# A change to a kernel

A Trainium2 kernel in Tile for eight cores. Each change is traced through the code before it is run; then its result is given, and at the end why.

## The reference

~~~python
import jax, jax.numpy as jnp
from jax import lax
import numpy as np
D_MODEL = 1024
BATCH = 1
SEQ = 2048
DEPTH = 1
HG_HEADS = 8
HG_DK = 128
HG_DV = D_MODEL // HG_HEADS
HG_CHUNK = 64
RET_HEADS = 8
RET_DV = D_MODEL // RET_HEADS
RET_DK = RET_DV // 2
RET_CHUNK = 128
ROPE_BASE = 10000.0
EPS = 1e-6
HG_Q = HG_HEADS * HG_DK
HG_V = HG_HEADS * HG_DV
RET_Q = RET_HEADS * RET_DK
RET_V = RET_HEADS * RET_DV
SPLITS = [HG_Q, HG_Q, HG_V, HG_V, RET_Q, RET_Q, RET_V, RET_V, D_MODEL, D_MODEL]
D_IN = sum(SPLITS)
kernel_name = "hybrid_hgrn2_retention_gated_block"
def rms_norm(x, g):
    xf = x.astype(jnp.float32)
    y = xf * lax.rsqrt(jnp.mean(xf * xf, axis=-1, keepdims=True) + EPS)
    return (y * g.astype(jnp.float32)).astype(x.dtype)
def head_rms_norm(o, g):
    H, d = o.shape[-2], o.shape[-1]
    y = o * lax.rsqrt(jnp.mean(o * o, axis=-1, keepdims=True) + EPS)
    y = y * g.astype(jnp.float32).reshape(H, d)
    return y.reshape(o.shape[0], o.shape[1], H * d)
def rotary(t, pos):
    dk = t.shape[-1]
    inv_freq = 1.0 / (ROPE_BASE ** jnp.linspace(0.0, 1.0, dk // 2, dtype=jnp.float32))
    ang = pos.astype(jnp.float32)[:, None] * inv_freq[None, :]
    cos = jnp.cos(ang)[None, :, None, :]
    sin = jnp.sin(ang)[None, :, None, :]
    t1, t2 = t[..., : dk // 2], t[..., dk // 2:]
    return jnp.concatenate([t1 * cos - t2 * sin, t1 * sin + t2 * cos], axis=-1)
def hgrn2_chunkwise(q, fpre, v, lb):
    B, L, H, dk = q.shape
    dv = v.shape[-1]
    C = HG_CHUNK
    N = L // C
    q = jax.nn.silu(q)
    lbh = lb.astype(jnp.float32).reshape(H, dk)
    f = lbh + (1.0 - lbh) * jax.nn.sigmoid(fpre)
    k = 1.0 - f
    logf = jnp.log(f)
    def to_chunks(t):
        return t.reshape(B, N, C, H, t.shape[-1]).transpose(1, 0, 3, 2, 4)
    mask = jnp.tril(jnp.ones((C, C), dtype=bool))[:, :, None]
    def step(S, inp):
        qc, kc, lfc, vc = inp
        b = jnp.cumsum(lfc, axis=2)
        inter = jnp.einsum('bhtd,bhde->bhte', qc * jnp.exp(b), S)
        diff = b[:, :, :, None, :] - b[:, :, None, :, :]
        decay = jnp.exp(jnp.where(mask, diff, -jnp.inf))
        A = jnp.einsum('bhtsd,bhsd->bhts', qc[:, :, :, None, :] * decay, kc)
        intra = jnp.einsum('bhts,bhse->bhte', A, vc)
        b_last = b[:, :, -1:, :]
        S_new = jnp.exp(b_last[:, :, 0, :])[..., None] * S + jnp.einsum(
            'bhsd,bhse->bhde', kc * jnp.exp(b_last - b), vc)
        return S_new, inter + intra
    S0 = jnp.zeros((B, H, dk, dv), jnp.float32)
    _, o = lax.scan(step, S0, (to_chunks(q), to_chunks(k), to_chunks(logf), to_chunks(v)))
    return o.transpose(1, 0, 3, 2, 4).reshape(B, L, H, dv)
def retention_chunkwise(q, k, v):
    B, L, H, dk = q.shape
    dv = v.shape[-1]
    C = RET_CHUNK
    N = L // C
    log_gamma = jnp.log(1.0 - jnp.exp2(-5.0 - jnp.arange(H, dtype=jnp.float32)))
    k = k * (dk ** -0.5)
    qc = q.reshape(B, N, C, H, dk).transpose(0, 3, 1, 2, 4)
    kc = k.reshape(B, N, C, H, dk).transpose(0, 3, 1, 2, 4)
    vc = v.reshape(B, N, C, H, dv).transpose(0, 3, 1, 2, 4)
    idx = jnp.arange(C, dtype=jnp.float32)
    rel = idx[:, None] - idx[None, :]
    Dm = jnp.where(rel >= 0, jnp.exp(log_gamma[:, None, None] * jnp.maximum(rel, 0.0)), 0.0)
    scores = jnp.einsum('bhnid,bhnjd->bhnij', qc, kc) * Dm[:, None]
    intra = jnp.einsum('bhnij,bhnje->bhnie', scores, vc)
    zeta = jnp.exp(log_gamma[:, None] * (C - 1.0 - idx))
    chunk_state = jnp.einsum('bhnjd,bhnje->bhnde', kc * zeta[:, None, :, None], vc)
    chunk_decay = jnp.exp(log_gamma * C)[None, :, None, None]
    def step(R, s):
        return chunk_decay * R + s, R
    R0 = jnp.zeros((B, H, dk, dv), jnp.float32)
    _, R_prev = lax.scan(step, R0, chunk_state.transpose(2, 0, 1, 3, 4))
    R_prev = R_prev.transpose(1, 2, 0, 3, 4)
    xi = jnp.exp(log_gamma[:, None] * (idx + 1.0))
    cross = jnp.einsum('bhnid,bhnde->bhnie', qc * xi[:, None, :, None], R_prev)
    return (intra + cross).transpose(0, 2, 3, 1, 4).reshape(B, L, H, dv)
def setup_float32(seed: int = 0) -> dict:
    key = jax.random.key(0)
    ks = jax.random.split(key, 12)
    f32 = jnp.float32
    x = jax.random.normal(ks[0], (BATCH, SEQ, D_MODEL), f32)
    c = jax.random.normal(ks[1], (BATCH, D_MODEL), f32)
    norm_g = 1.0 + 0.05 * jax.random.normal(ks[2], (DEPTH, D_MODEL), f32)
    w_ada = 0.5 * D_MODEL ** -0.5 * jax.random.normal(ks[3], (DEPTH, D_MODEL, 3 * D_MODEL), f32)
    b_ada = 0.02 * jax.random.normal(ks[4], (DEPTH, 3 * D_MODEL), f32)
    w_in = D_MODEL ** -0.5 * jax.random.normal(ks[5], (DEPTH, D_MODEL, D_IN), f32)
    hg_lb_logits = 0.5 * jax.random.normal(ks[6], (DEPTH + 1, HG_Q), f32)
    hg_norm_g = 1.0 + 0.05 * jax.random.normal(ks[7], (DEPTH, HG_V), f32)
    ret_norm_g = 1.0 + 0.05 * jax.random.normal(ks[8], (DEPTH, RET_V), f32)
    w_out = D_MODEL ** -0.5 * jax.random.normal(ks[9], (DEPTH, D_MODEL, D_MODEL), f32)
    final_g = 1.0 + 0.05 * jax.random.normal(ks[10], (D_MODEL,), f32)
    return {"x": x, "c": c, "norm_g": norm_g, "w_ada": w_ada, "b_ada": b_ada,
            "w_in": w_in, "hg_lb_logits": hg_lb_logits, "hg_norm_g": hg_norm_g,
            "ret_norm_g": ret_norm_g, "w_out": w_out, "final_g": final_g}
def reference_float32(x, c, norm_g, w_ada, b_ada, w_in, hg_lb_logits, hg_norm_g, ret_norm_g, w_out, final_g):
    B, L, D = x.shape
    pos = jnp.arange(L, dtype=jnp.int32)
    lower_bounds = jnp.cumsum(jax.nn.softmax(hg_lb_logits.astype(jnp.float32), axis=0), axis=0)
    offsets = np.cumsum([0] + SPLITS)[1:-1].tolist()
    for layer in range(DEPTH):
        mod = jax.nn.silu(c) @ w_ada[layer] + b_ada[layer]
        shift, scale, gate = jnp.split(mod[:, None, :], 3, axis=-1)
        h = rms_norm(x, norm_g[layer]) * (1.0 + scale) + shift
        proj = h @ w_in[layer]
        (hq, hf, hi, hz, rq, rk, rv, rz, ga, gb) = jnp.split(proj, offsets, axis=-1)
        f32 = jnp.float32
        oA = hgrn2_chunkwise(hq.astype(f32).reshape(B, L, HG_HEADS, HG_DK),
                             hf.astype(f32).reshape(B, L, HG_HEADS, HG_DK),
                             hi.astype(f32).reshape(B, L, HG_HEADS, HG_DV),
                             lower_bounds[layer])
        uA = head_rms_norm(oA, hg_norm_g[layer]) * jax.nn.silu(hz.astype(f32))
        qB = rotary(rq.astype(f32).reshape(B, L, RET_HEADS, RET_DK), pos)
        kB = rotary(rk.astype(f32).reshape(B, L, RET_HEADS, RET_DK), pos)
        oB = retention_chunkwise(qB, kB, rv.astype(f32).reshape(B, L, RET_HEADS, RET_DV))
        uB = head_rms_norm(oB, ret_norm_g[layer]) * jax.nn.silu(rz.astype(f32))
        m = (jax.nn.sigmoid(ga.astype(f32)) * uA + jax.nn.sigmoid(gb.astype(f32)) * uB).astype(x.dtype)
        x = x + gate * (m @ w_out[layer])
    return rms_norm(x, final_g)
_drawn_inputs = setup_float32
def setup_float32(seed=0):
    import zlib
    import numpy as np
    out = dict(_drawn_inputs(seed))
    spreads = {}
    factors = {'norm_g': 4.096, 'b_ada': 3.833, 'hg_lb_logits': 8.0, 'hg_norm_g': 8.0, 'ret_norm_g': 8.0}
    for name, (base, spread) in spreads.items():
        noise = np.random.default_rng([zlib.crc32(name.encode()), seed]).standard_normal(out[name].shape)
        drawn = base * np.exp(spread * noise) if base else spread * noise
        out[name] = __import__('jax').numpy.asarray(drawn.astype(out[name].dtype))
    for name, factor in factors.items():
        out[name] = (out[name] * factor).astype(out[name].dtype)
    return out
def setup_inputs():
    return {k: jnp.asarray(v).astype(jnp.bfloat16) for k, v in setup_float32(0).items()}
def reference(**inputs):
    out = reference_float32(**{k: v.astype(jnp.float32) for k, v in inputs.items()})
    return jax.tree.map(lambda v: v.astype(jnp.bfloat16), out)
~~~

## The kernel

This version passes the check below.

~~~python
import numpy as np
import ml_dtypes
import concourse.bass as bass
from concourse import mybir
BF = mybir.dt.bfloat16
F32 = mybir.dt.float32
U16 = mybir.dt.uint16
A = mybir.AluOpType
AF = mybir.ActivationFunctionType
D, L, P = 1024, 2048, 128
NB, CB = 4, 4
EPS = 1e-6
GROUP = [list(range(8))]
LEVELS = (1, 2, 4, 8, 16, 32, 64)
def input_shard_spec():
    return {"c": (None, ("core_a", "core_b", "hbm")), "w_ada": (None, ("core_a", "core_b", "hbm"), None)}
def _tables():
    pos = np.arange(L, dtype=np.float64)
    inv = 1.0 / (10000.0 ** np.linspace(0.0, 1.0, 32))
    ang = pos[:, None] * inv[None, :]
    cs = np.stack([np.cos(ang), np.sin(ang)])
    cs = cs.reshape(2, 16, P, 32).transpose(2, 0, 1, 3)
    rot = np.zeros((8, P, 2, 16, 2, 32))
    gam = np.zeros((8, P, 1), np.float32)
    i = np.arange(P, dtype=np.float64)
    for h in range(8):
        g = 1.0 - 2.0 ** (-5.0 - h)
        rot[h, :, :, :, 0, :] = cs * (g ** (i + 1))[:, None, None, None]
        rot[h, :, :, :, 1, :] = cs * (g ** -(i + 1) * 64.0 ** -0.5)[:, None, None, None]
        gam[h] = g ** 128
    s = np.arange(P)[:, None]
    masks = np.zeros((P, 7 * 64 + P + P), np.uint16)
    for li, c in enumerate(LEVELS):
        t = np.array([u for u in range(P) if (u // c) % 2 == 1])[None, :]
        masks[:, li * 64:(li + 1) * 64] = (s // (2 * c) == t // (2 * c)) & ((s // c) % 2 == 0)
    masks[:, 448:448 + P] = np.eye(P)
    masks[:, 448 + P:] = s <= np.arange(P)[None, :]
    return (rot.reshape(8, P, 2048).astype(ml_dtypes.bfloat16), gam, masks,
            np.eye(P).astype(ml_dtypes.bfloat16))
def kernel(tc, ins, outs):
    nc = tc.nc
    ET = mybir.EngineType
    with tc.manual_schedule(engines={ET.PE, ET.DVE, ET.Activation, ET.Pool, ET.SP}):
        _kernel(tc, nc, ins, outs[0])
def _kernel(tc, nc, ins, out):
    V, S, G, T = nc.vector, nc.scalar, nc.gpsimd, nc.tensor
    rot_np, gam_np, mask_np, eye_np = _tables()
    rot_d = nc.inline_tensor(rot_np, name="rot_tab")
    gam_d = nc.inline_tensor(gam_np, name="gam_tab")
    mask_d = nc.inline_tensor(mask_np, name="mask_tab")
    eye_d = nc.inline_tensor(eye_np, name="eye_tab")
    with tc.sbuf_pool(name="const", bufs=1) as cp, \
            tc.sbuf_pool(name="work", bufs=2) as wp, \
            tc.psum_pool(name="psum", bufs=2) as pp:
        def ptile(tag, shape=(P, 512), dt=F32, bufs=2):
            return pp.tile(list(shape), dt, tag=tag, name=tag, bufs=bufs)
        def const(name, shape, dt=BF):
            return cp.tile(list(shape), dt, name=name)
        eye = const("eye", [P, P])
        rows = const("rows", [34, P])
        xt = [const(f"xt{j}", [P, D]) for j in range(2)]
        wada = const("wada", [P, 3 * D])
        W = const("W", [P, 8, 1152])
        wout = const("wout", [P, 8, D])
        rot = const("rot", [P, 2, 16, 64])
        gam = const("gam", [P, 1], F32)
        masks = const("masks", [P, 704], U16)
        gnrm = const("gnrm", [P, 2, P])
        fing = const("fing", [P, D])
        mhalf = const("mhalf", [P, 16], F32)
        ones = const("ones", [P, P])
        warm = const("warm", [P, 512])
        mall = const("mall", [P, 8, 16], F32)
        gall = const("gall", [P, 8, 8], F32)
        hTp = [const(f"hTp{j}", [P, 2, 8, 8, 64]) for j in range(2)]
        hT = [hTp[b // 2][:, b % 2] for b in range(NB)]
        mrecv = [const(f"mrecv{j}", [P, 8, P]) for j in range(2)]
        orecv = [const(f"orecv{j}", [P, 8, D]) for j in range(2)]
        csl32 = const("csl32", [P, 3], F32)
        csl = const("csl", [P, 1])
        ccol = const("ccol", [P, 1])
        S.dma_start(out=ccol[:], in_=ins["c"].rearrange("o p -> p o"))
        S.dma_start(out=wada[:, 0:2048], in_=ins["w_ada"][0, :, 0:2048])
        pid = nc.sync.partition_id()
        SP = nc.sync
        def load_x(j, h):
            SP.dma_start(out=xt[j][64 * h:64 * h + 64, :],
                         in_=ins["x"][0, bass.ds(pid * 64 + 512 * (2 * j + h), 64), :])
        wi = ins["w_in"][0].rearrange("(k p) n -> p k n", p=P)
        def loadw(dst, src, n):
            SP.dma_start(out=W[:, :, dst:dst + n], in_=wi[:, :, bass.ds(pid * n + src, n)])
        def hold(ap):
            V.memset(ap, 0.0)
        load_x(0, 0)
        load_x(0, 1)
        SP.dma_start(out=eye[:], in_=eye_d[:, :])
        loadw(128, 1024, 128)
        SP.dma_start(out=rows[0:24, :], in_=ins["b_ada"].rearrange("o (k p) -> (o k) p", p=P))
        SP.dma_start(out=rows[24:32, :], in_=ins["norm_g"].rearrange("o (k p) -> (o k) p", p=P))
        SP.dma_start(out=rows[32:34, :], in_=ins["hg_lb_logits"][:, bass.ds(pid * 128, 128)])
        loadw(0, 0, 128)
        loadw(256, 2048, 128)
        V.memset(warm[:], 0.0)
        V.memset(mhalf[:], -0.5)
        V.memset(ones[:], 1.0)
        S.activation(csl32[:, 2:3], mhalf[:, 0:1], AF.Sigmoid)
        def dummy(n):
            pw = ptile("st", bufs=1)
            for _ in range(n):
                T.matmul(pw[:], ones[:], warm[:], start=True, stop=True)
        dummy(6)
        S.activation(csl32[:, 0:1], ccol[:], AF.Sigmoid)
        V.tensor_tensor(csl[:], ccol[:], csl32[:, 0:1], A.mult)
        mpart = const("mpart", [P, 24], F32)
        amod = const("amod", [P, 24], F32)
        gate = const("gate", [P, D])
        snd = [const(f"snd{b}", [P, 8, 64]) for b in range(NB)]
        xsq = const("xsq", [P, D])
        xn = [const(f"xn{j}", [P, D]) for j in range(2)]
        xr = const("xr", [P, 4], F32)
        pt = ptile("tr", (P, 1024), BF, 1)
        cc_box = tc.collective(replica_groups=GROUP, sems=14, stream="all",
                               shared_outs=[mall[:], gall[:]] + hT + [t[:] for t in mrecv] + [t[:] for t in orecv])
        cc = cc_box.__enter__()
        def bcast(i, dst, src, pat, kw="repeat"):
            inc = cc.remote_dma_broadcast_einops(dst, src, remote_sem=cc.sems[i], **{kw: pat})
            cc.wait_inc(cc.sems[i], inc, acquire=[dst])
        RP, HP, AP_ = "R p f -> S p R f", "R p k f -> S p k R f", "R p S f -> S p R f"
        pm = ptile("proj")
        for n in range(16):
            T.matmul(pm[:, n:n + 1], wada[:, 128 * n:128 * n + 128], csl[:], start=True, stop=True)
        V.tensor_copy(mpart[:, 0:16], pm[:, 0:16])
        dummy(5)
        bcast(0, mall[:], mpart[:, 0:16], RP)
        Asb = [const(f"Asb{i}", [P, CB, P]) for i in range(2)]
        qkr = [const(f"qkr{i}", [P, CB, 192]) for i in range(2)]
        for i in range(2):
            G.memset(Asb[i][:], 0.0)
            G.memset(qkr[i][:], 0.0)
        def xnorm(j):
            S.activation(xsq[:], xt[j][:], AF.Square, accum_out=xr[:, j:j + 1])
            V.tensor_scalar(xr[:, j:j + 1], xr[:, j:j + 1], 1.0 / D, EPS, A.mult, A.add)
            G.tensor_tensor(xr[:, 2 + j:3 + j], xr[:, j:j + 1], mhalf[:, 0:1], A.pow)
            V.tensor_scalar(xn[j][:], xt[j][:], xr[:, 2 + j:3 + j], None, A.mult)
        def xtrans(j):
            px = ptile("lev", (P, 1024), BF)
            for k in range(8):
                T.transpose(px[:, 128 * k:128 * k + 128], xn[j][:, 128 * k:128 * k + 128], eye[:])
            return px[:].rearrange("p (k h i) -> p k h i", k=8, h=2)
        xnorm(0)
        px0 = xtrans(0)
        V.tensor_copy(snd[0][:, 0:4], px0[:, 0:4, 0, :])
        bcast(1, hT[0][:, 0:4], snd[0][:, 0:4], HP)
        S.copy(snd[0][:, 4:8], px0[:, 4:8, 0, :])
        bcast(2, hT[0][:, 4:8], snd[0][:, 4:8], HP)
        S.copy(snd[1][:], px0[:, :, 1, :])
        hold(W[0:1, 0, 384:385])
        loadw(384, 4096, 64)
        loadw(448, 4608, 64)
        loadw(512, 5120, 128)
        SP.dma_start(out=masks[:], in_=mask_d[:, :])
        load_x(1, 0)
        load_x(1, 1)
        T.transpose(pt[:, 0:34], rows[:], eye[0:34, 0:34])
        cols = const("cols", [P, 34], F32)
        V.tensor_copy(cols[:], pt[:, 0:34])
        lb = const("lb", [P, 4], F32)
        V.tensor_tensor(lb[:, 0:1], cols[:, 32:33], cols[:, 33:34], A.subtract)
        S.activation(lb[:, 1:2], lb[:, 0:1], AF.Sigmoid)
        S.activation(lb[:, 2:3], lb[:, 0:1], AF.Sigmoid, scale=-1.0)
        V.tensor_scalar(lb[:, 3:4], lb[:, 2:3], -1.0, None, A.mult)
        V.tensor_reduce(amod[:, 0:16], mall[:].rearrange("p r f -> p f r"), mybir.AxisListType.X, A.add)
        V.tensor_tensor(amod[:, 0:16], amod[:, 0:16], cols[:, 0:16], A.add)
        V.scalar_tensor_tensor(amod[:, 8:16], amod[:, 8:16], 1.0, cols[:, 24:32], A.add, A.mult)
        dummy(8)
        ofin = [const(f"ofin{j}", [P, D]) for j in range(2)]
        pending = []
        def defer(n, fn):
            pending.append([n, fn])
        def tick():
            for it in pending:
                it[0] -= 1
            ready = [it for it in pending if it[0] <= 0]
            pending[:] = [it for it in pending if it[0] > 0]
            for _, fn in ready:
                fn()
        def flush():
            while pending:
                tick()
        st = [dict() for _ in range(NB)]
        def projT(b, col):
            ps = ptile("proj")
            o4 = ps[:].rearrange("p (r i c) -> p c r i", r=2, c=CB)
            for k in range(8):
                T.matmul(o4, W[:, k, col:col + 128],
                         hT[b][:, k].rearrange("p (c r) i -> p c r i", r=2), start=(k == 0), stop=(k == 7))
                if k == 3:
                    tick()
                    yield None
            tick()
            yield ps
        def projN(b, c, lo, hi):
            ps = ptile("proj")
            for k in range(8):
                T.matmul(ps[:, 0:hi - lo], hT[b][:, k].rearrange("p r i -> p (r i)")[:, 128 * c:128 * c + 128],
                         W[:, k, lo:hi], start=(k == 0), stop=(k == 7))
                if k == 3:
                    tick()
                    yield None
            tick()
            yield ps
        def gen_qf(b):
            d = st[b]
            for ps in projT(b, 128):
                if ps is None:
                    yield
            sg = wp.tile([P, 512], F32, name="sg", bufs=1)
            S.activation(sg[:], ps[:], AF.Sigmoid)
            d["f"] = f = wp.tile([P, P, CB], F32, name="f")
            d["kk"] = kk = wp.tile([P, P, CB], BF, name="kk")
            d["Tf"] = Tf = [f[:]]
            d["Tb"] = Tb = []
            G.tensor_scalar(f[:].rearrange("p t c -> p (t c)"), sg[:], lb[:, 2:3], lb[:, 1:2], A.mult, A.add)
            n = P
            for _ in range(7):
                n //= 2
                tf = wp.tile([P, n, CB], F32, name=f"tf{n}", bufs=(2 if n == 1 else 1))
                pr = Tf[-1].rearrange("p (n two) c -> p n two c", two=2)
                G.tensor_tensor(tf[:], pr[:, :, 0, :], pr[:, :, 1, :], A.mult)
                Tf.append(tf[:])
            defer(1, lambda: V.tensor_scalar(kk[:].rearrange("p t c -> p (t c)"), sg[:], lb[:, 3:4], lb[:, 2:3], A.mult, A.add))
            def tbcopy(i):
                def go():
                    tb = wp.tile([P, P >> i, CB], BF, name=f"tb{P >> i}")
                    S.copy(tb[:], Tf[i])
                    Tb.append(tb[:])
                return go
            for i in range(7):
                defer(2 + i, tbcopy(i))
            yield
            for ps in projT(b, 0):
                if ps is None:
                    yield
            sq = wp.tile([P, 512], BF, name="sq", bufs=1)
            S.activation(sq[:], ps[:], AF.Sigmoid)
            d["q"] = q = wp.tile([P, P, CB], BF, name="q")
            defer(1, lambda: V.tensor_tensor(q[:].rearrange("p t c -> p (t c)"), ps[:], sq[:], A.mult))
            yield
        def gen_v(b):
            d = st[b]
            d["vv"] = vv = wp.tile([P, CB, 384], BF, name="vv")
            m1 = wp.tile([P, CB, 2, 2, 32], BF, name="m1", bufs=1)
            m2 = wp.tile([P, CB, 2, 2, 32], BF, name="m2", bufs=1)
            qkr_ = qkr[b % 2]
            qk = vv[:, :, 128:256].rearrange("p c (a h d) -> p c a h d", a=2, h=2)
            rv_ = qkr_[:, :, 0:128].rearrange("p c (a h d) -> p c a h d", a=2, h=2)
            def rotary(c0):
                cc = slice(c0, c0 + 2)
                for hh in range(2):
                    cs = [rot[:, w, CB * b + c0:CB * b + c0 + 2, :].rearrange("p c (a d) -> p c a d", a=2) for w in range(2)]
                    G.tensor_tensor(m1[:, cc, :, hh, :], qk[:, cc, :, hh, :], cs[0], A.mult)
                    G.tensor_tensor(m2[:, cc, :, hh, :], qk[:, cc, :, hh, :], cs[1], A.mult)
                G.tensor_tensor(rv_[:, cc, :, 0, :], m1[:, cc, :, 0, :], m2[:, cc, :, 1, :], A.subtract)
                G.tensor_tensor(rv_[:, cc, :, 1, :], m1[:, cc, :, 1, :], m2[:, cc, :, 0, :], A.add)
            for c in range(CB):
                for ps in projN(b, c, 256, 640):
                    if ps is None:
                        yield
                S.copy(vv[:, c, :], ps[:, 0:384])
                if c % 2:
                    rotary(c - 1)
                yield
        def gen_g(b):
            d = st[b]
            sz = wp.tile([P, CB, 512], BF, name="sz", bufs=1)
            zz = wp.tile([P, CB, 256], BF, name="zz", bufs=1)
            d["gg"] = gg = wp.tile([P, CB, 256], BF, name="gg")
            def mult_z(c, ps):
                return lambda: V.tensor_tensor(zz[:, c, :], ps[:, 0:256], sz[:, c, 0:256], A.mult)
            def mult_g(c):
                cc = slice(c - 1, c + 1)
                return lambda: V.tensor_tensor(gg[:, cc], zz[:, cc], sz[:, cc, 256:512], A.mult)
            for c in range(CB):
                for ps in projN(b, c, 640, 1152):
                    if ps is None:
                        yield
                S.activation(sz[:, c, :], ps[:], AF.Sigmoid)
                defer(1, mult_z(c, ps))
                if c % 2:
                    cc = slice(c - 1, c + 1)
                    G.tensor_tensor(sz[:, cc, 256:512], sz[:, cc, 256:512],
                                    gnrm[:].rearrange("p a e -> p (a e)").unsqueeze(1).to_broadcast([P, 2, 256]), A.mult)
                    defer(3, mult_g(c))
                yield
        def gen_att(b):
            d = st[b]
            q, kk, Tf, Tb, vv = d["q"], d["kk"], d["Tf"], d["Tb"], d["vv"]
            qf = q[:].rearrange("p t c -> p (t c)")
            Ab = Asb[b % 2]
            qkr_ = qkr[b % 2]
            qkT = wp.tile([P, CB, 2, P], BF, name="qkT", bufs=1)
            sc = wp.tile([P, CB, P], BF, name="sc", bufs=1)
            kt = wp.tile([P, CB, P], BF, name="kt", bufs=1)
            def ret_t():
                pq = ptile("tr", (P, 1024), BF, 1)
                for c in range(CB):
                    T.transpose(pq[:, 256 * c:256 * c + 128], qkr_[:, c, 0:128], eye[:])
                    T.transpose(pq[:, 256 * c + 128:256 * c + 256], qkr_[:, c, 64:192], eye[:])
                S.copy(qkT[:].rearrange("p c a t -> p (c a t)"), pq[:])
            def ret_s():
                pscr = ptile("lev")
                for c in range(CB):
                    T.matmul(pscr[:, 128 * c:128 * c + 128], qkT[:, c, 1, :], qkT[:, c, 0, :], start=True, stop=True)
                V.tensor_tensor(sc[:], pscr[:].rearrange("p (c t) -> p c t", c=CB),
                                masks[:, 576:704].unsqueeze(1).to_broadcast([P, CB, P]), A.mult)
            def ret_u():
                pst = ptile("st", bufs=1)
                for c in range(CB):
                    T.matmul(pst[:, 128 * c:128 * c + 128], qkr_[:, c, 64:192], vv[:, c, 256:384], start=True, stop=True)
                d["R"] = Rn = wp.tile([P, CB, P], F32, name="Rn")
                d["Rb"] = Rb = wp.tile([P, CB, P], BF, name="Rb")
                for c in range(CB):
                    prev = Rn[:, c - 1] if c else (st[b - 1]["R"][:, CB - 1] if b else None)
                    if prev is None:
                        V.tensor_copy(Rn[:, 0], pst[:, 0:128])
                    else:
                        V.scalar_tensor_tensor(Rn[:, c], prev, gam[:, 0:1], pst[:, 128 * c:128 * c + 128], A.mult, A.add)
                S.activation(Rb[:], Rn[:], AF.Copy, scale=gam[:, 0:1])
            def outs(a, lhs, vo, lhs2, key):
                po = ptile("o")
                for c in range(CB):
                    first = b == 0 and c == 0
                    T.matmul(po[:, 128 * c:128 * c + 128], lhs(c), vv[:, c, vo:vo + 128], start=True, stop=first)
                    if not first:
                        T.matmul(po[:, 128 * c:128 * c + 128], lhs2(c), d[key][:, c - 1] if c else st[b - 1][key][:, CB - 1],
                                 start=False, stop=True)
                for c in range(CB):
                    S.activation(junk[:], po[:, 128 * c:128 * c + 128], AF.Square, accum_out=ss[:, a, c:c + 1])
                G.tensor_scalar(ss[:, a], ss[:, a], 1.0 / P, EPS, A.mult, A.add)
                G.tensor_tensor(rs[:, a], ss[:, a], mhalf[:, 0:CB], A.pow)
                return po
            def gated(a, po):
                for c in range(CB):
                    V.scalar_tensor_tensor(m_[:, a, c, :], po[:, 128 * c:128 * c + 128], rs[:, a, c:c + 1],
                                           d["gg"][:, c, 128 * a:128 * a + 128], A.mult, A.mult)
            ss = wp.tile([P, 2, CB], F32, name="ss")
            rs = wp.tile([P, 2, CB], F32, name="rs")
            junk = wp.tile([P, P], BF, name="junk")
            m_ = wp.tile([P, 2, CB, P], BF, name="m_", bufs=1)
            pd = ptile("lev")
            for c in range(CB):
                T.matmul(pd[:, 128 * c:128 * c + 128], kk[:, :, c], q[:, :, c], start=True, stop=True)
            V.tensor_tensor(qf, qf, Tb[0].rearrange("p t c -> p (t c)"), A.mult)
            V.copy_predicated(Ab[:], masks[:, 448:576].unsqueeze(1).to_broadcast([P, CB, P]),
                              pd[:].rearrange("p (c t) -> p c t", c=CB))
            yield 1
            for li, c2 in enumerate(LEVELS):
                qv = q[:].rearrange("p (n two w) c -> p n two w c", two=2, w=c2)
                kv = kk[:].rearrange("p (n two w) c -> p n two w c", two=2, w=c2)
                nb = 64 // c2
                pl_ = ptile("lev")
                for c in range(CB):
                    T.matmul(pl_[:, 64 * c:64 * c + 64].rearrange("p (n w) -> p n w", w=c2),
                             kk[:, :, c], qv[:, :, 1, :, c], start=True, stop=True)
                tbv = Tb[li].rearrange("p (n two) c -> p n two c", two=2)
                for dst, src in ((qv[:, :, 1], tbv[:, :, 0, :]), (kv[:, :, 0], tbv[:, :, 1, :])):
                    V.tensor_tensor(dst, dst, src.unsqueeze(2).to_broadcast([P, nb, c2, CB]), A.mult)
                Av = Ab[:].rearrange("p c (n two w) -> p c n two w", two=2, w=c2)
                if c2 == 64 or c2 == 1:
                    ov = Av[:, :, 0, 1, :] if c2 == 64 else Av[:, :, :, 1, 0]
                    V.copy_predicated(ov, masks[:, 64 * li:64 * li + 64].unsqueeze(1).to_broadcast([P, CB, 64]),
                                      pl_[:, 0:256].rearrange("p (c t) -> p c t", c=CB))
                else:
                    V.copy_predicated(
                        Av[:, :, :, 1, :],
                        masks[:, 64 * li:64 * li + 64].rearrange("p (n w) -> p n w", w=c2).unsqueeze(1).to_broadcast([P, CB, nb, c2]),
                        pl_[:, 0:256].rearrange("p (c n w) -> p c n w", c=CB, w=c2))
                yield 1
                if li == 2:
                    ret_t()
                    yield 1
                if li == 3:
                    ret_s()
                    ret_u()
                    yield 1
                if li == 6:
                    poB = outs(1, lambda c: sc[:, c, :], 256, lambda c: qkT[:, c, 0, :], "Rb")
                    yield 1
            pk = ptile("tr", (P, 1024), BF, 1)
            for c in range(CB):
                T.transpose(pk[:, 128 * c:128 * c + 128], kk[:, :, c], eye[:])
            S.copy(kt[:].rearrange("p c d -> p (c d)"), pk[:, 0:512])
            yield 2
            pst = ptile("st", bufs=1)
            for c in range(CB):
                T.matmul(pst[:, 128 * c:128 * c + 128], kt[:, c, :], vv[:, c, 0:128], start=True, stop=True)
            d["S"] = Sn = wp.tile([P, CB, P], F32, name="Sn")
            d["Sb"] = Sb = wp.tile([P, CB, P], BF, name="Sb")
            for c in range(CB):
                prev = Sn[:, c - 1] if c else (st[b - 1]["S"][:, CB - 1] if b else None)
                if prev is None:
                    V.tensor_copy(Sn[:, 0], pst[:, 0:128])
                else:
                    V.scalar_tensor_tensor(Sn[:, c], prev, Tf[7][:, 0, c:c + 1], pst[:, 128 * c:128 * c + 128], A.mult, A.add)
            S.copy(Sb[:], Sn[:])
            yield 2
            poA = outs(0, lambda c: Ab[:, c, :], 0, lambda c: q[:, :, c], "Sb")
            yield 1
            gated(1, poB)
            yield 1
            gated(0, poA)
            V.tensor_tensor(m_[:, 0], m_[:, 0], m_[:, 1], A.add)
            yield 1.5
            pmt = ptile("tr", (P, 1024), BF, 1)
            mT = wp.tile([P, 512], BF, name="mT")
            for c in range(CB):
                T.transpose(pmt[:, 128 * c:128 * c + 128], m_[:, 0, c, :], eye[:])
            S.copy(mT[:], pmt[:, 0:512])
            mdst = mrecv[b // 2][:, :, 64 * (b % 2):64 * (b % 2) + 64]
            bcast(7 + b, mdst, mT[:].rearrange("p (s f) -> p s f", s=8), AP_, "rearrange")
            yield 0.5
        def gen_fin(blocks, sem, early=True):
            j = blocks[0] // 2
            lo, hi = 64 * (blocks[0] % 2), 64 * (blocks[-1] % 2) + 64
            of = ofin[j]
            orv = orecv[j][lo:hi]
            py = [None, None]
            yb = wp.tile([P, D], F32, name="yb", bufs=1)
            fs = wp.tile([P, 4], F32, name="fs")
            junk = wp.tile([P, 512], BF, name="fj", bufs=1)
            for hh in range(2):
                py[hh] = ptile("proj")
                T.matmul(py[hh][0:hi], eye[:, 0:hi], xt[j][:, 512 * hh:512 * hh + 512], start=True, stop=False)
                for k in range(8):
                    T.matmul(py[hh][0:hi], mrecv[j][:, k, 0:hi], wout[:, k, 512 * hh:512 * hh + 512], start=False, stop=(k == 7))
                    if k == 3:
                        tick()
                        yield
                tick()
                S.activation(junk[lo:hi], py[hh][lo:hi], AF.Square, accum_out=fs[lo:hi, hh:hh + 1])
                if early:
                    S.copy(yb[lo:hi, 512 * hh:512 * hh + 512], py[hh][lo:hi])
                yield
            V.tensor_tensor(fs[lo:hi, 2:3], fs[lo:hi, 0:1], fs[lo:hi, 1:2], A.add)
            V.tensor_scalar(fs[lo:hi, 2:3], fs[lo:hi, 2:3], 1.0 / D, EPS, A.mult, A.add)
            G.tensor_tensor(fs[lo:hi, 3:4], fs[lo:hi, 2:3], mhalf[lo:hi, 0:1], A.pow)
            for hh in range(2):
                V.scalar_tensor_tensor(of[lo:hi, 512 * hh:512 * hh + 512], yb[lo:hi, 512 * hh:512 * hh + 512] if early else py[hh][lo:hi], fs[lo:hi, 3:4],
                                       fing[lo:hi, 512 * hh:512 * hh + 512], A.mult, A.mult)
            bcast(sem, orv, of[lo:hi], RP)
            for b in blocks:
                SP.dma_start(out=out[0, 512 * b:512 * b + 512, :].rearrange("(r i) d -> i r d", i=64),
                             in_=orecv[j][64 * (b % 2):64 * (b % 2) + 64, :, :])
        def run(*gens):
            for g in gens:
                for _ in g:
                    pass
            flush()
        def chain(*gens):
            for g in gens:
                yield from g
        def merge(a, b, scale=1.0):
            acc = 0.0
            for w in a:
                acc += w * scale
                if acc < 1.0:
                    tick()
                while acc >= 1.0:
                    if next(b, tick) is tick:
                        tick()
                    acc -= 1.0
            for _ in b:
                pass
            flush()
        for k in range(8):
            if k % 3 == 2:
                S.activation(hT[0][:, k], hT[0][:, k], AF.Identity, bias=amod[:, k:k + 1], scale=amod[:, 8 + k:9 + k])
            else:
                V.tensor_scalar(hT[0][:, k], hT[0][:, k], amod[:, 8 + k:9 + k], amod[:, k:k + 1], A.mult, A.add)
        def affine(b):
            for k in range(8):
                V.tensor_scalar(snd[b][:, k, :], snd[b][:, k, :], amod[:, 8 + k:9 + k], amod[:, k:k + 1], A.mult, A.add)
            bcast(b + 2, hT[b], snd[b][:], HP)
        affine(1)
        hold(W[0:1, 0, 640:641])
        SP.dma_start(out=rot[:].rearrange("p a b c -> p (a b c)"), in_=rot_d[bass.ds(pid, 1), :, :].rearrange("o p f -> (o p) f"))
        SP.dma_start(out=gam[:], in_=gam_d[bass.ds(pid, 1), :, :].rearrange("o p f -> (o p) f"))
        loadw(640, 3072, 128)
        loadw(768, 6144, 128)
        loadw(896, 7168, 128)
        loadw(1024, 8192, 128)
        SP.dma_start(out=gnrm[:, 0, :], in_=ins["hg_norm_g"][:, bass.ds(pid * 128, 128)].to_broadcast([P, P]))
        SP.dma_start(out=gnrm[:, 1, :], in_=ins["ret_norm_g"][:, bass.ds(pid * 128, 128)].to_broadcast([P, P]))
        SP.dma_start(out=wada[:, 2048:3072], in_=ins["w_ada"][0, :, 2048:3072])
        run(chain(gen_qf(0), gen_v(0)))
        def gen_x1():
            xnorm(1)
            for _ in range(4):
                yield
            px1 = xtrans(1)
            S.copy(snd[2][:], px1[:, :, 0, :])
            S.copy(snd[3][:], px1[:, :, 1, :])
            yield
            affine(2)
            yield
            affine(3)
        def gen_gate():
            pmg = ptile("proj")
            for n in range(8):
                T.matmul(pmg[:, n:n + 1], wada[:, 2048 + 128 * n:2176 + 128 * n], csl[:], start=True, stop=True)
            V.tensor_copy(mpart[:, 16:24], pmg[:, 0:8])
            bcast(6, gall[:], mpart[:, 16:24], RP)
            SP.dma_start(out=wout[:], in_=ins["w_out"][0].rearrange("(k p) n -> p k n", p=P))
            SP.dma_start(out=fing[:], in_=ins["final_g"].rearrange("(o n) -> o n", o=1).to_broadcast([P, D]))
            for _ in range(6):
                yield
            V.tensor_reduce(amod[:, 16:24], gall[:].rearrange("p r f -> p f r"), mybir.AxisListType.X, A.add)
            V.tensor_tensor(amod[:, 16:24], amod[:, 16:24], cols[:, 16:24], A.add)
            dg = xsq[:].rearrange("p (k e) -> p k e", k=8)
            for k in range(8):
                V.tensor_scalar(dg[:, k], eye[:], amod[:, 16 + k:17 + k], None, A.mult)
            yield
            yield
            for h in range(2):
                pg = ptile("proj")
                for k in range(4):
                    T.matmul(pg[:, 128 * k:128 * k + 128], ones[:], dg[:, 4 * h + k], start=True, stop=True)
                S.copy(gate[:, 512 * h:512 * h + 512], pg[:])
                yield
        def gen_wout():
            for k in range(8):
                V.tensor_tensor(wout[:, k, :], wout[:, k, :], gate[:], A.mult)
                yield
                yield
        def both(a, b):
            for _ in a:
                next(b, None)
                yield
            for _ in b:
                yield
        merge(gen_att(0), both(chain(gen_qf(1), gen_g(0), gen_v(1)), chain(gen_x1(), gen_gate())))
        merge(gen_att(1), both(chain(gen_qf(2), gen_g(1), gen_v(2)), gen_wout()))
        merge(gen_att(2), chain(gen_qf(3), gen_g(2), gen_fin([0, 1], 11), gen_v(3)), 1.25)
        merge(gen_att(3), chain(gen_g(3), gen_fin([2], 12)), 0.8)
        run(gen_fin([3], 13, False))
        cc_box.__exit__(None, None, None)
~~~

## The check

Each version is built for the chip and then run in the instruction-level simulator with its race detector on. The run must end, and the outputs must be finite and agree with the reference within bounds. A version can fail by a data race, a semaphore race, a deadlock, NaN or inf, wrong values, a read of memory that it has not written, or a refusal by the build. The simulator fills memory that was never written with NaN and refuses most reads of bytes that still belong to an earlier tile. Tile gives a tile its slot at its first write; tiles of one tag take their slots in the order in which the code first writes them, while other ready work may be reordered; a deadlock over slots is found when the kernel is built.

## Change 1, to the kernel above

~~~diff
--- before.py
+++ after.py
@@ -100,6 +100,7 @@
         SP.dma_start(out=rows[32:34, :], in_=ins["hg_lb_logits"][:, bass.ds(pid * 128, 128)])
         loadw(0, 0, 128)
         loadw(256, 2048, 128)
+        SP.dma_start(out=wada[:, 2048:3072], in_=ins["w_ada"][0, :, 2048:3072])
         V.memset(warm[:], 0.0)
         V.memset(mhalf[:], -0.5)
         V.memset(ones[:], 1.0)
@@ -108,7 +109,7 @@
             pw = ptile("st", bufs=1)
             for _ in range(n):
                 T.matmul(pw[:], ones[:], warm[:], start=True, stop=True)
-        dummy(6)
+        dummy(8)
         S.activation(csl32[:, 0:1], ccol[:], AF.Sigmoid)
         V.tensor_tensor(csl[:], ccol[:], csl32[:, 0:1], A.mult)
         mpart = const("mpart", [P, 24], F32)
@@ -117,7 +118,7 @@
         snd = [const(f"snd{b}", [P, 8, 64]) for b in range(NB)]
         xsq = const("xsq", [P, D])
         xn = [const(f"xn{j}", [P, D]) for j in range(2)]
-        xr = const("xr", [P, 4], F32)
+        xr = const("xr", [P, 8], F32)
         pt = ptile("tr", (P, 1024), BF, 1)
         cc_box = tc.collective(replica_groups=GROUP, sems=14, stream="all",
                                shared_outs=[mall[:], gall[:]] + hT + [t[:] for t in mrecv] + [t[:] for t in orecv])
@@ -130,49 +131,63 @@
         for n in range(16):
             T.matmul(pm[:, n:n + 1], wada[:, 128 * n:128 * n + 128], csl[:], start=True, stop=True)
         V.tensor_copy(mpart[:, 0:16], pm[:, 0:16])
-        dummy(5)
+        dummy(9)
         bcast(0, mall[:], mpart[:, 0:16], RP)
+        def xnorm(j):
+            S.activation(xsq[:, 0:512], xt[j][:, 0:512], AF.Square, accum_out=xr[:, 4 * j:4 * j + 1])
+            if j == 0:
+                V.tensor_tensor(xsq[:, 512:1024], xt[j][:, 512:1024], xt[j][:, 512:1024], A.mult)
+                V.tensor_reduce(xr[:, 1:2], xsq[:, 512:1024], mybir.AxisListType.X, A.add)
+            else:
+                S.activation(xsq[:, 512:1024], xt[j][:, 512:1024], AF.Square, accum_out=xr[:, 4 * j + 1:4 * j + 2])
+        def xscale(j):
+            G.tensor_tensor(xr[:, 4 * j + 2:4 * j + 3], xr[:, 4 * j:4 * j + 1], xr[:, 4 * j + 1:4 * j + 2], A.add)
+            G.tensor_scalar(xr[:, 4 * j + 2:4 * j + 3], xr[:, 4 * j + 2:4 * j + 3], 1.0 / D, EPS, A.mult, A.add)
+            G.tensor_tensor(xr[:, 4 * j + 3:4 * j + 4], xr[:, 4 * j + 2:4 * j + 3], mhalf[:, 0:1], A.pow)
+        def xmul(j):
+            for h in range(2):
+                V.tensor_scalar(xn[j][:, 512 * h:512 * h + 512], xt[j][:, 512 * h:512 * h + 512], xr[:, 4 * j + 3:4 * j + 4], None, A.mult)
+        def xtrans(j):
+            px = ptile("lev", (P, 1024), BF)
+            for k in range(8):
+                T.transpose(px[:, 128 * k:128 * k + 128], xn[j][:, 128 * k:128 * k + 128], eye[:])
+            return px[:].rearrange("p (k h i) -> p k h i", k=8, h=2)
+        cols = const("cols", [P, 34], F32)
+        lb = const("lb", [P, 4], F32)
+        xnorm(0)
+        xscale(0)
+        T.transpose(pt[:, 0:34], rows[:], eye[0:34, 0:34])
+        V.tensor_copy(cols[:], pt[:, 0:34])
+        xmul(0)
+        px0 = xtrans(0)
+        V.tensor_copy(snd[0][:, 0:4], px0[:, 0:4, 0, :])
+        bcast(1, hT[0][:, 0:4], snd[0][:, 0:4], HP)
+        S.copy(snd[0][:, 4:8], px0[:, 4:8, 0, :])
+        bcast(2, hT[0][:, 4:8], snd[0][:, 4:8], HP)
+        V.tensor_reduce(amod[:, 0:16], mall[:].rearrange("p r f -> p f r"), mybir.AxisListType.X, A.add)
+        V.tensor_tensor(amod[:, 0:16], amod[:, 0:16], cols[:, 0:16], A.add)
+        V.scalar_tensor_tensor(amod[:, 8:16], amod[:, 8:16], 1.0, cols[:, 24:32], A.add, A.mult)
+        S.copy(snd[1][:], px0[:, :, 1, :])
+        hold(W[0:1, 0, 384:385])
+        loadw(384, 4096, 64)
+        loadw(448, 4608, 64)
+        loadw(512, 5120, 128)
+        load_x(1, 0)
+        load_x(1, 1)
+        SP.dma_start(out=masks[:], in_=mask_d[:, :])
+        V.tensor_tensor(lb[:, 0:1], cols[:, 32:33], cols[:, 33:34], A.subtract)
+        S.activation(lb[:, 1:2], lb[:, 0:1], AF.Sigmoid)
+        S.activation(lb[:, 2:3], lb[:, 0:1], AF.Sigmoid, scale=-1.0)
+        G.tensor_scalar(lb[:, 3:4], lb[:, 2:3], -1.0, None, A.mult)
+        pmg = ptile("o")
+        for n in range(8):
+            T.matmul(pmg[:, n:n + 1], wada[:, 2048 + 128 * n:2176 + 128 * n], csl[:], start=True, stop=True)
+        dummy(8)
         Asb = [const(f"Asb{i}", [P, CB, P]) for i in range(2)]
         qkr = [const(f"qkr{i}", [P, CB, 192]) for i in range(2)]
         for i in range(2):
             G.memset(Asb[i][:], 0.0)
             G.memset(qkr[i][:], 0.0)
-        def xnorm(j):
-            S.activation(xsq[:], xt[j][:], AF.Square, accum_out=xr[:, j:j + 1])
-            V.tensor_scalar(xr[:, j:j + 1], xr[:, j:j + 1], 1.0 / D, EPS, A.mult, A.add)
-            G.tensor_tensor(xr[:, 2 + j:3 + j], xr[:, j:j + 1], mhalf[:, 0:1], A.pow)
-            V.tensor_scalar(xn[j][:], xt[j][:], xr[:, 2 + j:3 + j], None, A.mult)
-        def xtrans(j):
-            px = ptile("lev", (P, 1024), BF)
-            for k in range(8):
-                T.transpose(px[:, 128 * k:128 * k + 128], xn[j][:, 128 * k:128 * k + 128], eye[:])
-            return px[:].rearrange("p (k h i) -> p k h i", k=8, h=2)
-        xnorm(0)
-        px0 = xtrans(0)
-        V.tensor_copy(snd[0][:, 0:4], px0[:, 0:4, 0, :])
-        bcast(1, hT[0][:, 0:4], snd[0][:, 0:4], HP)
-        S.copy(snd[0][:, 4:8], px0[:, 4:8, 0, :])
-        bcast(2, hT[0][:, 4:8], snd[0][:, 4:8], HP)
-        S.copy(snd[1][:], px0[:, :, 1, :])
-        hold(W[0:1, 0, 384:385])
-        loadw(384, 4096, 64)
-        loadw(448, 4608, 64)
-        loadw(512, 5120, 128)
-        SP.dma_start(out=masks[:], in_=mask_d[:, :])
-        load_x(1, 0)
-        load_x(1, 1)
-        T.transpose(pt[:, 0:34], rows[:], eye[0:34, 0:34])
-        cols = const("cols", [P, 34], F32)
-        V.tensor_copy(cols[:], pt[:, 0:34])
-        lb = const("lb", [P, 4], F32)
-        V.tensor_tensor(lb[:, 0:1], cols[:, 32:33], cols[:, 33:34], A.subtract)
-        S.activation(lb[:, 1:2], lb[:, 0:1], AF.Sigmoid)
-        S.activation(lb[:, 2:3], lb[:, 0:1], AF.Sigmoid, scale=-1.0)
-        V.tensor_scalar(lb[:, 3:4], lb[:, 2:3], -1.0, None, A.mult)
-        V.tensor_reduce(amod[:, 0:16], mall[:].rearrange("p r f -> p f r"), mybir.AxisListType.X, A.add)
-        V.tensor_tensor(amod[:, 0:16], amod[:, 0:16], cols[:, 0:16], A.add)
-        V.scalar_tensor_tensor(amod[:, 8:16], amod[:, 8:16], 1.0, cols[:, 24:32], A.add, A.mult)
-        dummy(8)
         ofin = [const(f"ofin{j}", [P, D]) for j in range(2)]
         pending = []
         def defer(n, fn):
@@ -326,19 +341,22 @@
                     else:
                         V.scalar_tensor_tensor(Rn[:, c], prev, gam[:, 0:1], pst[:, 128 * c:128 * c + 128], A.mult, A.add)
                 S.activation(Rb[:], Rn[:], AF.Copy, scale=gam[:, 0:1])
-            def outs(a, lhs, vo, lhs2, key):
+            def intra(lhs, vo):
                 po = ptile("o")
                 for c in range(CB):
-                    first = b == 0 and c == 0
-                    T.matmul(po[:, 128 * c:128 * c + 128], lhs(c), vv[:, c, vo:vo + 128], start=True, stop=first)
-                    if not first:
-                        T.matmul(po[:, 128 * c:128 * c + 128], lhs2(c), d[key][:, c - 1] if c else st[b - 1][key][:, CB - 1],
-                                 start=False, stop=True)
+                    T.matmul(po[:, 128 * c:128 * c + 128], lhs(c), vv[:, c, vo:vo + 128], start=(c == 0), stop=False,
+                             skip_group_check=True)
+                return po
+            def inter(po, lhs, key):
+                for c in range(CB):
+                    if b or c:
+                        T.matmul(po[:, 128 * c:128 * c + 128], lhs(c), d[key][:, c - 1] if c else st[b - 1][key][:, CB - 1],
+                                 start=False, stop=(c == CB - 1), skip_group_check=True)
+            def norms(a, po):
                 for c in range(CB):
                     S.activation(junk[:], po[:, 128 * c:128 * c + 128], AF.Square, accum_out=ss[:, a, c:c + 1])
                 G.tensor_scalar(ss[:, a], ss[:, a], 1.0 / P, EPS, A.mult, A.add)
                 G.tensor_tensor(rs[:, a], ss[:, a], mhalf[:, 0:CB], A.pow)
-                return po
             def gated(a, po):
                 for c in range(CB):
                     V.scalar_tensor_tensor(m_[:, a, c, :], po[:, 128 * c:128 * c + 128], rs[:, a, c:c + 1],
@@ -378,19 +396,23 @@
                 yield 1
                 if li == 2:
                     ret_t()
-                    yield 1
+                    yield 0.5
                 if li == 3:
                     ret_s()
+                    yield 0.5
+                if li == 4:
                     ret_u()
-                    yield 1
+                    yield 1.5
                 if li == 6:
-                    poB = outs(1, lambda c: sc[:, c, :], 256, lambda c: qkT[:, c, 0, :], "Rb")
-                    yield 1
+                    poB = intra(lambda c: sc[:, c, :], 256)
+                    inter(poB, lambda c: qkT[:, c, 0, :], "Rb")
+                    norms(1, poB)
+                    yield 0.5
             pk = ptile("tr", (P, 1024), BF, 1)
             for c in range(CB):
                 T.transpose(pk[:, 128 * c:128 * c + 128], kk[:, :, c], eye[:])
             S.copy(kt[:].rearrange("p c d -> p (c d)"), pk[:, 0:512])
-            yield 2
+            yield 1.5
             pst = ptile("st", bufs=1)
             for c in range(CB):
                 T.matmul(pst[:, 128 * c:128 * c + 128], kt[:, c, :], vv[:, c, 0:128], start=True, stop=True)
@@ -403,13 +425,24 @@
                 else:
                     V.scalar_tensor_tensor(Sn[:, c], prev, Tf[7][:, 0, c:c + 1], pst[:, 128 * c:128 * c + 128], A.mult, A.add)
             S.copy(Sb[:], Sn[:])
-            yield 2
-            poA = outs(0, lambda c: Ab[:, c, :], 0, lambda c: q[:, :, c], "Sb")
             yield 1
+            poA = intra(lambda c: Ab[:, c, :], 0)
+            yield 1.5
+            inter(poA, lambda c: q[:, :, c], "Sb")
+            norms(0, poA)
+            yield 1
+            if b == NB - 1:
+                flush()
             gated(1, poB)
-            yield 1
-            gated(0, poA)
-            V.tensor_tensor(m_[:, 0], m_[:, 0], m_[:, 1], A.add)
+            if b == NB - 1:
+                next(tail_fin)
+                next(tail_fin)
+            yield 1.5
+            for h in range(2):
+                for c in (2 * h, 2 * h + 1):
+                    V.scalar_tensor_tensor(m_[:, 0, c, :], poA[:, 128 * c:128 * c + 128], rs[:, 0, c:c + 1],
+                                           d["gg"][:, c, 0:128], A.mult, A.mult)
+                V.tensor_tensor(m_[:, 0, 2 * h:2 * h + 2], m_[:, 0, 2 * h:2 * h + 2], m_[:, 1, 2 * h:2 * h + 2], A.add)
             yield 1.5
             pmt = ptile("tr", (P, 1024), BF, 1)
             mT = wp.tile([P, 512], BF, name="mT")
@@ -491,56 +524,55 @@
         loadw(1024, 8192, 128)
         SP.dma_start(out=gnrm[:, 0, :], in_=ins["hg_norm_g"][:, bass.ds(pid * 128, 128)].to_broadcast([P, P]))
         SP.dma_start(out=gnrm[:, 1, :], in_=ins["ret_norm_g"][:, bass.ds(pid * 128, 128)].to_broadcast([P, P]))
-        SP.dma_start(out=wada[:, 2048:3072], in_=ins["w_ada"][0, :, 2048:3072])
-        run(chain(gen_qf(0), gen_v(0)))
+        SP.dma_start(out=wout[:], in_=ins["w_out"][0].rearrange("(k p) n -> p k n", p=P))
+        SP.dma_start(out=fing[:], in_=ins["final_g"].rearrange("(o n) -> o n", o=1).to_broadcast([P, D]))
+        V.tensor_copy(mpart[:, 16:24], pmg[:, 0:8])
+        bcast(6, gall[:], mpart[:, 16:24], RP)
         def gen_x1():
+            yield
+            yield
             xnorm(1)
-            for _ in range(4):
-                yield
+            xscale(1)
+            yield
+            yield
+            V.tensor_reduce(amod[:, 16:24], gall[:].rearrange("p r f -> p f r"), mybir.AxisListType.X, A.add)
+            V.tensor_tensor(amod[:, 16:24], amod[:, 16:24], cols[:, 16:24], A.add)
+            xmul(1)
+            yield
+            yield
             px1 = xtrans(1)
             S.copy(snd[2][:], px1[:, :, 0, :])
             S.copy(snd[3][:], px1[:, :, 1, :])
             yield
+            yield
             affine(2)
-            yield
             affine(3)
-        def gen_gate():
-            pmg = ptile("proj")
-            for n in range(8):
-                T.matmul(pmg[:, n:n + 1], wada[:, 2048 + 128 * n:2176 + 128 * n], csl[:], start=True, stop=True)
-            V.tensor_copy(mpart[:, 16:24], pmg[:, 0:8])
-            bcast(6, gall[:], mpart[:, 16:24], RP)
-            SP.dma_start(out=wout[:], in_=ins["w_out"][0].rearrange("(k p) n -> p k n", p=P))
-            SP.dma_start(out=fing[:], in_=ins["final_g"].rearrange("(o n) -> o n", o=1).to_broadcast([P, D]))
-            for _ in range(6):
-                yield
-            V.tensor_reduce(amod[:, 16:24], gall[:].rearrange("p r f -> p f r"), mybir.AxisListType.X, A.add)
-            V.tensor_tensor(amod[:, 16:24], amod[:, 16:24], cols[:, 16:24], A.add)
             dg = xsq[:].rearrange("p (k e) -> p k e", k=8)
             for k in range(8):
                 V.tensor_scalar(dg[:, k], eye[:], amod[:, 16 + k:17 + k], None, A.mult)
             yield
-            yield
             for h in range(2):
-                pg = ptile("proj")
+                pg = ptile("o")
                 for k in range(4):
                     T.matmul(pg[:, 128 * k:128 * k + 128], ones[:], dg[:, 4 * h + k], start=True, stop=True)
                 S.copy(gate[:, 512 * h:512 * h + 512], pg[:])
-                yield
+        def both(a, b):
+            for _ in a:
+                next(b, None)
+                yield
+            for _ in b:
+                yield
+        run(both(chain(gen_qf(0), gen_v(0)), gen_x1()))
         def gen_wout():
             for k in range(8):
                 V.tensor_tensor(wout[:, k, :], wout[:, k, :], gate[:], A.mult)
                 yield
                 yield
-        def both(a, b):
-            for _ in a:
-                next(b, None)
-                yield
-            for _ in b:
-                yield
-        merge(gen_att(0), both(chain(gen_qf(1), gen_g(0), gen_v(1)), chain(gen_x1(), gen_gate())))
-        merge(gen_att(1), both(chain(gen_qf(2), gen_g(1), gen_v(2)), gen_wout()))
+        merge(gen_att(0), chain(gen_qf(1), gen_g(0), gen_v(1)), 1.03)
+        merge(gen_att(1), both(chain(gen_qf(2), gen_g(1), gen_v(2)), gen_wout()), 1.03)
         merge(gen_att(2), chain(gen_qf(3), gen_g(2), gen_fin([0, 1], 11), gen_v(3)), 1.25)
-        merge(gen_att(3), chain(gen_g(3), gen_fin([2], 12)), 0.8)
+        tail_fin = gen_fin([2], 12)
+        merge(gen_att(3), gen_g(3), 0.55)
+        run(tail_fin)
         run(gen_fin([3], 13, False))
         cc_box.__exit__(None, None, None)
~~~

### Trace

1. The diff, hunk by hunk.
 - Load of `wada[:, 2048:3072]` moves into the first SP group.
 - `dummy(6)`→8 and `dummy(5)`→9: tag "st".
 - `xr` [P,4]→[P,8].
 - `xnorm` is split into `xnorm`/`xscale`/`xmul`. `cols`, `lb` and `pt` work is reordered, and the `mall` reduce moves before `S.copy(snd[1])`. `pmg` is computed early in tag "o". `lb[:,3:4]` goes to Pool. The `Asb`/`qkr` memsets move later.
 - `outs` becomes `intra`/`inter`/`norms`, with `start=(c == 0)` and `skip_group_check=True`.
 - `ret_u` moves to li==4; yield weights change; a `flush()` and two `next(tail_fin)` appear for b==3; the final gating runs in halves.
 - `gen_gate` dissolves into straight code and `gen_x1`; `pg` uses tag "o"; `wout`/`fing` loads move earlier; merge scales become 1.03, 1.03, 0.55; `run(tail_fin)` is added.

2. Early norm. `S.activation(xsq[:, 0:512], ... accum_out=xr[:, 4 * j:4 * j + 1])` gives column 0. `V.tensor_reduce(xr[:, 1:2], xsq[:, 512:1024]...)` gives column 1, in fp32. Pool adds columns 0 and 1 into 2 and raises 2 to -0.5 into 3; `xmul(0)` reads 3. For j=1 the columns are 4, 5, 6, 7, both sums from ScalarE. Every column is written before its read. The Pool operands are all SBUF. The second half's squares round to bf16 before summing, but 512 such roundings average out. Both inputs of the V multiply are the same AP, so they share a quadrant. `xr` grows by 16 bytes per partition, too little to matter.

3. Who writes before the first read elsewhere? `cols` comes from `pt` before the reduce that adds `cols[:, 0:16]`. `lb[:,2:3]` is written by S before Pool's `lb[:, 3:4]`. The `Asb`/`qkr` memsets still precede `gen_v(0)`'s rotary and `gen_att(0)`. `wada[:, 2048:]` is loaded before the `pmg` matmuls, and `csl` exists by then. `masks` is loaded before `gen_att(0)`. Closed by these lines' order.

4. Can the earlier `mall` reduce block cores on each other? The V queue now waits on semaphore 0 ahead of `hold(W...)`. Each core's contribution needs only `V.tensor_copy(mpart[:, 0:16], ...)` and `bcast(0, ...)`, both ahead of that wait on every core. For `gall`, `bcast(6, ...)` is traced before `run(...)` and its reduce sits in `gen_x1`. Semaphore indices remain distinct: 0, 1, 2, 3 (affine(1)), 6, 4, 5, 7–10, 11, 12, 13. No cycle and no shared semaphore.

5. PSUM slots. Tags are proj 2, lev 2, o 2, st 1, tr 1: eight banks, unchanged. Tag "o" now goes `pmg`, `pg` h=0, `pg` h=1, `poB`, `poA`, and so on. `pg` h=1 takes `pmg`'s slot; its last reader, `V.tensor_copy(mpart[:, 16:24], pmg[:, 0:8])`, is traced earlier. `poB` of block 0 follows both `S.copy(gate...)`, and later pairs follow the preceding block's gating. `px1` takes a "lev" slot in the run before attention starts. Every reuse follows its predecessor's last reader in program order.

6. Does dropping `start=True` for c=1..3 break the sums? The Trainium skill's PSUM page says a first_mm matmul clears the written bits of the whole 2 KiB bank in the quadrants written, and later matmuls without it overwrite where the bit is clear. `po` is [P,512] fp32, exactly one bank, and every output covers 128 partitions. The c=0 matmul clears all four quadrants; c=1, 2, 3 overwrite disjoint columns 128–255, 256–383, 384–511 and set their bits. `inter` then adds. No other start=True targets that bank between `intra` and `inter`: the interleaved matmuls use proj. Block 0, c=0 has no inter term, which matches the zero initial state. TensorE matmuls complete in program order. This is the documented idiom, and old data under cleared bits is never added.

7. Is `ret_u` at li==4 early enough? `d["Rb"]` is needed at li==6 and `sc` is made at li==3. `qkr[b % 2]` is not touched by `gen_v(b+1)`, which uses the other parity. `d["Sb"]` is written before the yield that precedes `poA`, so `inter` finds it. Closed.

8. Is `d["gg"]` complete at `gated(1, poB)`? The weights before it are 1 + 7 + 0.5 + 0.5 + 1.5 + 0.5 + 1.5 + 1 + 1.5 + 1 = 16. Blocks 0 and 1: 16·1.03 = 16.48, so 16 nexts. `gen_qf` yields 4 times and `gen_g` 8, so gates finish at next 12, with `defer(3, mult_g(3))` pending. Nexts 13, 14, 15 each tick once in `projN`; the third fires it by next 15, before gating. Block 2: 16·1.25 = 20 nexts, 12 for the gates, then ticks inside `gen_fin`. All complete.

9. Block 3: 16·0.55 = 8.8, so 8 nexts. `gen_g` yields twice per c, so next 8 runs c=3's activation and its defers; it occurs at weight 15 (8.25). `mult_z` and `mult_g` may still be pending at gating, a real hazard, but `flush()` immediately before `gated(1, poB)` runs them in order, z first. The hazard closes on that line.

10. `tail_fin`. It is a local of `_kernel`, assigned before `merge(gen_att(3), ...)`, so the closure resolves. The first next runs k=0..3 of `py[0]`, the second k=4..7, the square and the `yb` copy. It reads `mrecv[1][:, k, 0:64]`, delivered by semaphore 9 from block 2. `py[0]` takes a proj slot after the flush read the last gate tile. The ninth next on `gen_g` only ends it. `run(tail_fin)` then does `py[1]`, still on columns 0:64, while semaphore 10's remote writes land in 64:128: disjoint bytes. Its broadcast and output follow in the same order on all cores. `yb` has its earlier readers traced before it is rewritten.

11. `gen_x1` needs ten nexts; `chain(gen_qf(0), gen_v(0))` gives 12, so `affine(2)`, `affine(3)` and `gate` all finish before attention. `dg` reuses `xsq` after `xnorm(1)`, with the V-after-S write order tracked by Tile. `gate` precedes `gen_wout`, whose 16 yields fit within 20, and `fin([0,1])` comes later.

12. Half gating: c=0,1, then the add over 0:2, then c=2,3 and the add over 2:4. Each slice of `m_[:, 0]` is written before its add, and `m_[:, 1]` by `gated(1, poB)`. The transposes follow.

13. No fault stands. The riskiest new accesses are the single-start accumulation, closed by `start=(c == 0)` on a bank-sized tile, and block 3's gate read, closed by `flush()`. A remaining doubt is how the builder takes `skip_group_check`, which the printed lines do not show. The forecast is a pass.

Verdict before the run: it passes the check (chance of passing: 88 in 100).

### Result

The version passed the check.

## Why change 1 passed

A near version gave wrong values:

~~~text
AssertionError: relative error 8.515330e-01 > 2e-2
assert 0.8515329548017544 < 0.02
~~~

From that version to this one:

~~~diff
--- before.py
+++ after.py
@@ -345,5 +345,5 @@
                 po = ptile("o")
                 for c in range(CB):
-                    T.matmul(po[:, 128 * c:128 * c + 128], lhs(c), vv[:, c, vo:vo + 128], start=True, stop=(b == 0 and c == 0),
+                    T.matmul(po[:, 128 * c:128 * c + 128], lhs(c), vv[:, c, vo:vo + 128], start=(c == 0), stop=False,
                              skip_group_check=True)
                 return po
@@ -352,5 +352,5 @@
                     if b or c:
                         T.matmul(po[:, 128 * c:128 * c + 128], lhs(c), d[key][:, c - 1] if c else st[b - 1][key][:, CB - 1],
-                                 start=False, stop=True, skip_group_check=True)
+                                 start=False, stop=(c == CB - 1), skip_group_check=True)
             def norms(a, po):
                 for c in range(CB):
~~~

The place most easily broken is the split of `outs` into `intra` and `inter`. All four `intra` matmuls of a `po` tile now run before any `inter` matmul, so four column groups are open at once in one bank: `po` is [P, 512] fp32, 2 KiB per partition. The deciding rule is on the Trainium skill's PSUM page: a matmul with `first_mm` clears the written bits, not the data, over the whole bank in the quadrants it writes, and a later one without it overwrites where the bit is clear.

The near version wrote `start=True` for every c. After the start at c=3 the bits of columns 0 to 383 were all clear, so the inter matmuls for c=0, 1, 2 (c=1, 2 in block 0, which has none for c=0) replaced the intra sums; only c=3 added. That agrees with its message, a relative error of 8.515330e-01, finite.

With `start=(c == 0)` the bits are cleared once. Matmuls c=1, 2, 3 overwrite their own 128 columns and set their bits, and every `inter` adds. The differing `stop` flags have no effect on hardware by the same page.

The kernel before the change also used `start=True` for every c, but there each inter matmul followed its own intra matmul directly, before the next start.

Block 3's last `mult_g`, still deferred after 8 steps of `gen_g`, is run by `flush()` before `gated(1, poB)`.

The trace in hindsight. The forecast was right. Step 6 decided it, through `start=(c == 0)` on a bank-sized tile and the bits' clearing rule; steps 8 and 9 closed the gate read.

Step 6's words "the interleaved matmuls use proj" hold. No yield separates `intra` and `inter` for `poB`; at the `yield 1.5` of `poA` only matmuls of `projN` can come between, and they write "proj" tiles.

Recounted: weights sum to 16; 16.48, 20 and 8.8 give 16, 20 and 8 steps; `gen_x1` has 9 yields, so ten nexts finish it, as step 11 says; 12 are available.

Step 9 is wrong, without harm, that `flush()` runs `mult_z`. After the eighth next the merge's `acc` goes from 0.25 to 0.8, so `tick()` fires `mult_z` for c=3 before gating, and `flush()` has only `mult_g` left. Step 10's last gate tile is therefore read by that tick, not by the flush; `py[0]` still comes after it.

The pass settles step 13's doubt about `skip_group_check`: the build accepted it.

To carry over. When accumulation groups that share a PSUM bank are reordered so that several are open at once, check that only the first matmul into that bank and quadrant carries the start flag, and that the groups use disjoint columns.
